# A change to a kernel

A Trainium2 kernel in raw Bass for eight cores. Each change is traced through the code before it is run; then its result is given, and at the end why.

## The inputs

From the reference program:

~~~python
D_MODEL = 1024
BATCH = 8
SEQ = 2048
DEPTH = 2
N_A = max(1, DEPTH // 2)
N_B = DEPTH - N_A
D_CONV = D_MODEL
CONV_K = 3
N_HEADS = 16
HEAD_DIM = D_MODEL // N_HEADS
D_ATTN = N_HEADS * HEAD_DIM
Q_BLOCK = 128
EPS = 1e-6
def setup_inputs(seed: int = 0) -> dict:
    key = jax.random.key(seed)
    ks = jax.random.split(key, 20)
    D = D_MODEL
    nrm = lambda k, shape, s: jax.random.normal(k, shape, jnp.float32) * s
    return {
        "x": nrm(ks[0], (BATCH, SEQ, D), 1.0),
        "c": nrm(ks[1], (BATCH, D), 1.0),
        "a_mod_w": nrm(ks[2], (N_A, D, 3 * D), 0.02),
        "a_mod_b": nrm(ks[3], (N_A, 3 * D), 0.01),
        "a_norm_g": 1.0 + nrm(ks[4], (N_A, D), 0.02),
        "a_w_in": nrm(ks[5], (N_A, D, 4 * D_CONV), D ** -0.5),
        "a_conv_w": nrm(ks[6], (N_A, CONV_K, D_CONV), CONV_K ** -0.5),
        "a_w_out": nrm(ks[7], (N_A, D_CONV, D), D_CONV ** -0.5),
        "kv_mod_w": nrm(ks[8], (D, 2 * D), 0.02),
        "kv_mod_b": nrm(ks[9], (2 * D,), 0.01),
        "kv_norm_g": 1.0 + nrm(ks[10], (D,), 0.02),
        "w_kv": nrm(ks[11], (D, 2 * D_ATTN), D ** -0.5),
        "b_mod_w": nrm(ks[12], (N_B, D, 3 * D), 0.02),
        "b_mod_b": nrm(ks[13], (N_B, 3 * D), 0.01),
        "b_norm_g": 1.0 + nrm(ks[14], (N_B, D), 0.02),
        "b_w_qz": nrm(ks[15], (N_B, D, 2 * D_ATTN), D ** -0.5),
        "b_w_out": nrm(ks[16], (N_B, D_ATTN, D), D_ATTN ** -0.5),
        "final_norm_g": 1.0 + nrm(ks[17], (D,), 0.02),
    }
~~~

## The kernel

This version passes the check below. Parts that the changes do not touch are left out, as marked.

~~~python
import contextlib
import numpy as np
import concourse.bass as bass
import concourse.mybir as mybir
from concourse.bass_utils import run_bass_kernel_spmd
F32 = mybir.dt.float32
BF16 = mybir.dt.bfloat16
AF = mybir.ActivationFunctionType
ALU = mybir.AluOpType
D = 1024
S = 2048
NB = 8
TT = 512
NTT = S // TT
EPS = 1e-6
NSTG = 4
ARENA = 44600
NX, NL, NZG = 5, 3, 6
GMA, GMKV, GMB = 0, 8, 16
GORDER = [3, 1, 2, 0]
EMAX = 2.0 ** 31
ZMAX = 2.0 ** 60
class Task:
    def __init__(self, kind, jh, tt=0, jo=0, nsteps=1, cost=0.0, bank=True, free_at=1, after=()):
        self.kind, self.jh, self.tt, self.jo = kind, jh, tt, jo
        self.nsteps, self.cost, self.bank, self.free_at = nsteps, cost, bank, free_at
        self.after = list(after)
        self.bank_free, self.at, self.done = None, {}, False
COUNTS = {
    ("prep", 0): ["prep", "prep"], ("prep", 1): ["b3", "b3", "b3"],
# ... lines 31 to 38 left out
FREED_BY = {"prep": "b3", "k": "kq", "q": "kq", "v": "vev", "z": "zb", "out": "xb", "fin": "ln"}
class Waits:
    def __init__(self, e):
        self.e, self.passed = e, {}
    def wait_ge(self, sem, value):
        if value > self.passed.get(sem.name, 0):
            self.passed[sem.name] = value
            self.e.wait_ge(sem, value)
def make_units():
    return [(jh, qt, b) for jh in range(8) for qt in range(4) for b in range(2 * qt + 1, -1, -1)]
class Plan:
    def __init__(self, units, counts):
        self.units = units
        self.cnt = dict(counts)
        n = len(units)
        self.pre, self.mid, self.tail = ({s: [] for s in range(-4, n + 2)} for _ in range(3))
        self.bg, self.inflight = [], []
        self.bank_busy, self.freed = False, None
        self.task, self.chain_of = {}, {}
        chain = 0
        self.queue_pair(0, -100)
        self.queue_pair(1, 6)
        for s in range(-4, n + 2):
            need = []
            if 0 <= s - 1 < n:
                jh, qt, b = units[s - 1]
                need.append(("v", jh, b // 2))
                self.chain_of[s - 1] = chain
                if b == 0:
                    need.append(("z", jh, qt))
                    self.ensure(need, self.pre[s])
                    self.end_chain(s, jh, qt)
                    chain += 1
            if s + 4 < n:
                jh, qt, b = units[s + 4]
                need += [("k", jh, b // 2), ("q", jh, qt)]
            self.ensure(need, self.pre[s])
            spent = 0.0
            for where in (self.mid[s], self.tail[s]):
                self.advance(where)
                if s == n + 1:
                    while self.bg or self.inflight:
                        self.start(s + 1000, where)
                        self.advance(where)
                elif spent == 0.0 or (self.bg and spent + self.bg[0][1].cost <= 1.9):
                    spent += self.start(s, where)
    def add(self, ready, task):
        self.bg.append([ready, task])
        self.task[(task.kind, task.jh, task.tt) + ((task.jo,) if task.kind == "out" else ())] = task
    def queue_pair(self, jh, ready):
        if jh == 0:
            self.add(ready, Task("prep", 0, nsteps=6, cost=1.9))
        for tt in range(NTT):
            self.add(ready, Task("k", jh, tt, nsteps=2, cost=1.7, after=[self.task[("prep", jh, 0)]] if tt == 0 else ()))
            self.add(ready, Task("q", jh, tt, nsteps=2, cost=1.7))
            self.add(ready, Task("v", jh, tt, nsteps=2, cost=1.8))
            self.add(ready, Task("z", jh, tt, nsteps=6, cost=1.7))
        if jh + 2 < 8:
            self.add(ready, Task("load", jh + 2, bank=False))
        if jh + 1 < 8:
            self.add(ready, Task("prep", jh + 1, nsteps=6, cost=1.9))
    def end_chain(self, s, jh, qt):
        if jh % 4 == 3:
            outs = [Task("out", jh // 4, qt, jo, nsteps=2, cost=0.9) for jo in range(8)]
            at = 0
            while at < len(self.bg) and self.bg[at][1].kind == "out":
                at += 1
            for k, t in enumerate(outs):
                self.bg.insert(at + k, [s + 1, t])
                self.task[("out", t.jh, qt, t.jo)] = t
            if jh == 3 and qt == 3:
                self.bg.insert(at + 8, [s + 1, Task("wo", 1, bank=False)])
            if jh == 7:
                self.bg.append([s + 1, Task("fin", jh, qt, nsteps=8, cost=0.5, free_at=4, after=outs)])
        if qt == 3 and jh + 2 < 8:
            self.queue_pair(jh + 2, s)
    def step(self, task, i, where):
        where.append((task, i))
        for name in COUNTS.get((task.kind, i), ()):
            self.cnt[name] = self.cnt.get(name, 0) + 1
            task.at[name] = self.cnt[name]
        if task.bank and i == task.free_at:
            self.freed = (FREED_BY[task.kind], task.at[FREED_BY[task.kind]])
            self.bank_busy = False
        if i == task.nsteps - 1:
            task.done = True
    def advance(self, where):
        for ent in list(self.inflight):
            self.step(ent[0], ent[1], where)
            ent[1] += 1
            if ent[0].done:
                self.inflight.remove(ent)
    def start(self, s, where):
        while self.bg and self.bg[0][0] <= s:
            t = self.bg[0][1]
            if (t.bank and self.bank_busy) or any(not a.done for a in t.after):
                return 0.0
            self.bg.pop(0)
            if t.bank:
                t.bank_free, self.bank_busy = self.freed, True
            self.step(t, 0, where)
            if not t.done:
                self.inflight.append([t, 1])
            if t.bank:
                return t.cost
        return 0.0
    def ensure(self, keys, where):
        while not all(k in self.task and self.task[k].done for k in keys):
            self.advance(where)
            self.start(10 ** 6, where)
def build_nc():
    nc = bass.Bass("TRN2", target_bir_lowering=False)
    dram = lambda name, shape, kind: nc.dram_tensor(name, shape, F32, kind=kind).ap()
# ... lines 152 to 161 left out
    with st:
        sb = lambda name, shape, dt: st.enter_context(nc.sbuf_tensor(name, shape, dt))
        xT = sb("xT_sb", [128, 8, S], F32)
        xn = sb("xn_sb", [128, 8, S], BF16)
        vecs = sb("vecs_sb", [128, 120], F32)
        mod = sb("mod_sb", [128, 64], F32)
        der = sb("der_sb", [128, 24], F32)
        derb = sb("derb_sb", [128, 24], BF16)
        shbc = sb("shbc_sb", [128, 8, 128], BF16)
        wch = sb("wch_sb", [128, 2, 8, 512], BF16)
        wo = sb("wo_sb", [128, 2, D], BF16)
# ... lines 173 to 175 left out
        ps = st.enter_context(nc.psum_tensor("ps", [128, 8, 512], F32))
# ... lines 177 to 199 left out
        Vt = cb_([2, 16, 128], BF16)
# ... lines 201 to 204 left out
        ez = cb_([1, TT], F32)[:, 0, :]
        zb = cb_([1, TT], F32)[:, 0, :]
        vbias = cb_([2, 128], F32)
        bias3 = cb_([2, 4], F32)
        nbz = cb_([2, 1], F32)
# ... lines 210 to 227 left out
        WCH = lambda k: wch[:, k] if k < 2 else wchX[:, k - 2]
        WO = lambda k: wo[:, k] if k < 2 else woX[:, k - 2]
        WOB = lambda k: wo[:, k] if k < 2 else woB[:, k - 2]
        U, SL, ONES = cst[:, 0, :], cst[:, 1, :], cst[:, 2, :]
        tl = lambda t: slice(t * TT, (t + 1) * TT)
        sem = lambda name: st.enter_context(nc.semaphore(name))
# ... lines 234 to 244 left out
        s_kq, s_ez, s_zb, s_zl, s_zs = sem("s_kq"), sem("s_ez"), sem("s_zb"), sem("s_zl"), sem("s_zs")
# ... lines 246 to 248 left out
        s_b3, s_fold, s_vev, s_xb, s_fx = sem("s_b3"), sem("s_fold"), sem("s_vev"), sem("s_xb"), sem("s_fx")
# ... lines 250 to 254 left out
        units = make_units()
        n = len(units)
        plan = Plan(units, {"sq": 64, "st": 64, "ln": 8, "rst": 8})
        c0_of = lambda u: max(0, 256 * (units[u][2] - 2 * units[u][1]))
        first = lambda u: units[u][2] == 2 * units[u][1] + 1
# ... lines 260 to 263 left out
            m_upto.append(m_upto[-1] + masked(u))
        gate = lambda jh, qt: zg[:, jh % NZG, tl(qt)]
        BG = ps[:, 7, :]
        its = [(jp, tt, jj) for jp in range(4) for tt in range(NTT) for jj in range(2)]
        xa_upto = lambda jp, tt: 8 * (4 * jp + tt)
        def loads_before(buf, j):
            return j // 4 + 1
        LOADS_A = {0: 2, 1: 2, 2: 2, 3: 2}
        def pool(e):
# ... lines 273 to 283 left out
            def load(src, srco, j, buf):
                for h in range(2):
                    e.dma_start(out=WCH(buf)[:, 4 * h:4 * h + 4, :], in_=src[j, :, 4 * h:4 * h + 4, :]).then_inc(s_w[buf], 16)
                e.dma_start(out=WO(buf), in_=srco[j]).then_inc(s_wo[buf], 16)
            load(wA_d, wAo_d, 0, 0)
            load(wA_d, wAo_d, 1, 1)
            def after_pair(jp):
                w.wait_ge(s_oA, xa_upto(jp + 1, 0))
                for jj in range(2):
                    j = 2 * jp + jj
                    if j + 4 < 8:
                        load(wA_d, wAo_d, j + 4, j % 4)
                    elif jp == 2:
                        load(wB_d, wBo_d, jj, jj)
# ... lines 298 to 311 left out
            def part(items):
                for t, i in items:
                    if t.kind == "load":
                        buf = t.jh % 2
                        w.wait_ge(s_pj, 16 * (t.jh - 1))
                        for h in range(2):
                            e.dma_start(out=wch[:, buf, 4 * h:4 * h + 4, :], in_=wB_d[t.jh, :, 4 * h:4 * h + 4, :]).then_inc(s_w[buf], 16)
                    elif t.kind == "wo":
                        w.wait_ge(s_out, 32)
                        for j in range(4):
                            e.dma_start(out=WOB(j), in_=wBo_d[4 + j]).then_inc(s_wob, 16)
                    elif t.kind == "z" and i == 2:
                        w.wait_ge(s_ez, t.at["ez"])
                        e.tensor_scalar(out=ez, in0=ez, scalar1=ZMAX, scalar2=None, op0=ALU.min).then_inc(s_zc, 1)
                    elif t.kind == "z" and i == 5:
                        w.wait_ge(s_zb, t.at["zb"])
                        w.wait_ge(s_zs, t.at["zs"])
                        if t.jh >= NZG:
                            w.wait_ge(s_out, 8 * (t.tt + 1))
                        e.tensor_tensor(out=gate(t.jh, t.tt), in0=zb, in1=ez, op=ALU.mult).then_inc(s_zg, 1)
            for s in range(-4, n + 2):
                part(plan.pre[s])
                part(plan.mid[s])
                part(plan.tail[s])
        def sync(e):
            w = Waits(e)
            def x_in(t):
                e.dma_start(out=xT[:, :, tl(t)], in_=xT_d[:, :, tl(t)]).then_inc(s_x[t], 16)
            e.dma_start(out=crep[:], in_=crep_d).then_inc(s_c, 16)
            e.dma_start(out=vecs[:], in_=vecs_d).then_inc(s_v, 16)
            x_in(0)
            for j in range(64):
                if j == 16:
                    for t in range(1, NTT):
                        x_in(t)
                if j >= NSTG:
                    w.wait_ge(s_red, j - NSTG + 1)
                e.dma_start(out=stage[:, j % NSTG, :], in_=modT_d[j]).then_inc(s_m[j % NSTG], 16)
            for s in range(-4, n + 2):
                for t, i in plan.pre[s] + plan.mid[s] + plan.tail[s]:
                    if t.kind == "fin" and i == 7:
                        w.wait_ge(s_fx, t.at["fx"])
                        e.dma_start(out=out_d[:, :, tl(t.tt)], in_=xT[:, :, tl(t.tt)]).then_inc(s_res, 16)
            w.wait_ge(s_res, 16 * NTT)
        def tensor(e):
            w = Waits(e)
            def stats(k0, cs, base, bank, src):
                for c in cs:
                    w.wait_ge(s_sq, base + c + 1)
                    e.matmul(ps[:, bank, :], lhsT=ONES, rhs=src[:, (k0 + c) % 3, :], start=(c == 0), stop=(c == 7)).then_inc(s_st, 1)
            def out_a(jp, tt, jos):
                r0 = (8 * jp + 2 * tt) % 4
# ... lines 364 to 425 left out
            def bank_free(t):
                if t.bank_free is not None:
                    w.wait_ge(freed_sem[t.bank_free[0]], t.bank_free[1])
                else:
                    w.wait_ge(s_ln, 8)
            def part(items):
                for t, i in items:
                    buf = t.jh % 2
                    if i == 0 and t.bank:
                        bank_free(t)
                    if t.kind == "prep" and i == 0:
                        w.wait_ge(s_w[buf], 32 * (LOADS_A[buf] + t.jh // 2 + 1))
                        w.wait_ge(s_der, 14)
                        for g in range(4):
                            for kc in range(8):
                                m = e.matmul(BG[:, g:g + 1], lhsT=wch[:, buf, kc, g * 128:(g + 1) * 128],
                                             rhs=derb[:, (8 if g < 2 else 16) + kc:(8 if g < 2 else 16) + kc + 1],
                                             start=(kc == 0), stop=(kc == 7))
                        m.then_inc(s_prep, 1)
                        for kc in range(8):
                            m = e.matmul(BG[:, 128:256], lhsT=shbc[:, kc, :], rhs=wch[:, buf, kc, 128:256], start=(kc == 0), stop=(kc == 7))
                        m.then_inc(s_prep, 1)
                    elif t.kind in ("k", "q", "z") and i == 0:
                        g = {"k": 0, "q": 2, "z": 3}[t.kind]
                        w.wait_ge(s_fold, 16 * (t.jh + 1))
                        w.wait_ge(s_xn, 32 + 8 * (t.tt + 1))
                        for kc in range(8):
                            m = e.matmul(BG, lhsT=wch[:, buf, kc, g * 128:(g + 1) * 128], rhs=xn[:, kc, tl(t.tt)],
                                         start=(kc == 0), stop=(kc == 7))
                        m.then_inc(s_pj, 1)
                    elif t.kind == "v" and i == 0:
                        w.wait_ge(s_fold, 16 * (t.jh + 1))
                        w.wait_ge(s_xn, 32 + 8 * (t.tt + 1))
                        for ii in range(4):
                            k0 = t.tt * TT + (ii // 2) * 256 + ii % 2
                            for kc in range(8):
                                m = e.matmul(BG[:, ii * 128:(ii + 1) * 128], lhsT=xn[:, kc, k0:k0 + 255:2],
                                             rhs=wch[:, buf, kc, 128:256], start=(kc == 0), stop=(kc == 7))
                        m.then_inc(s_pj, 1)
                    elif t.kind == "out" and i == 0:
                        if t.jh == 0:
                            for k in range(2):
                                w.wait_ge(s_wo[k], 16 * (LOADS_A[k] + 1))
                        w.wait_ge(s_wob, 32 if t.jh == 0 else 96)
                        w.wait_ge(s_oz, 4 * (4 * t.jh + 3) + t.tt + 1)
                        for j in range(4):
                            m = e.matmul(BG, lhsT=WOB(j)[:, t.jo * 128:(t.jo + 1) * 128], rhs=gate(4 * t.jh + j, t.tt),
                                         start=(j == 0), stop=(j == 3))
                        m.then_inc(s_out, 1)
                    elif t.kind == "fin" and i in (1, 2, 3):
                        base = 64 + 8 * t.tt
                        stats(base, {1: (0, 1, 2), 2: (3, 4, 5), 3: (6, 7)}[i], base, 7, sqF)
            for s in range(-4, n + 2):
                u = s
                if 0 <= u < n and not last(u):
                    w.wait_ge(s_P, u + 1)
                    for hh in range(2):
# ... lines 483 to 490 left out
                        i = e.matmul(ps[:, 4 + hh, c0_of(u):TT], lhsT=U, rhs=DLb[:, u % NL, hh, c0_of(u):TT], start=first(u), stop=True,
                                     skip_group_check=True)
                    i.then_inc(s_m1, 1)
                part(plan.pre[s])
                u = s - 1
                if 0 <= u < n:
                    jh, qt, b = units[u]
                    if first(u) and plan.chain_of[u] > 0:
                        w.wait_ge(s_oz, plan.chain_of[u])
                    w.wait_ge(s_A, u + 1)
                    w.wait_ge(s_vev, 4 * jh + b // 2 + 1)
                    for par in range(2):
                        for hh in range(2):
# ... lines 504 to 508 left out
                for par in range(2):
                    if 0 <= u < n:
                        jh, qt, b = units[u]
                        w.wait_ge(s_kq, 8 * jh + 2 * max(b // 2, qt) + 2)
                        if u > 0:
                            w.wait_ge(s_E, 2 * u - 1 + par)
                        for hh in range(2):
                            hs = slice(hh * 64, (hh + 1) * 64)
                            k0 = b * 256 + par
                            i = e.matmul(ps[:, 2 * par + hh, c0_of(u):TT], lhsT=kT[hs, jh % 2, k0:k0 + 255:2],
                                         rhs=qT[hs, jh % 2, qt * TT + c0_of(u):(qt + 1) * TT], start=True, stop=True)
                        i.then_inc(s_qk, 1)
                    part(plan.mid[s] if par == 0 else plan.tail[s])
        def scalar(e):
            w = Waits(e)
            def squares(k0, cs, tt, dst):
                for c in cs:
                    if k0 + c >= 3:
                        w.wait_ge(s_st, k0 + c - 2)
                    e.activation(out=dst[:, (k0 + c) % 3, :], in_=xT[:, c, tl(tt)], func=AF.Square).then_inc(s_sq, 1)
            def rsqrt(no, r):
                w.wait_ge(s_st, 8 * (no + 1))
                e.activation(out=r, in_=BG, func=AF.Ln, scale=1.0 / D, bias=EPS).then_inc(s_ln, 1)
                w.wait_ge(s_ln, no + 1)
                e.activation(out=r, in_=r, func=AF.Exp, scale=-0.5).then_inc(s_rst, 1)
            w.wait_ge(s_c, 16)
            e.activation(out=crep[:], in_=crep[:], func=AF.Silu).then_inc(s_silc, 1)
            w.wait_ge(s_x[0], 16)
            squares(0, range(8), 0, sq)
# ... lines 538 to 559 left out
            for tt in range(NTT):
                if tt == 0:
                    w.wait_ge(s_xa, xa_upto(4, 0))
                squares(32 + 8 * tt, range(8), tt, sq)
                w.wait_ge(s_xn, 32 + 8 * (tt - 1) if tt >= 2 else 32)
                rsqrt(4 + tt, rstd[:, tt % 2, :])
            def part(items):
                for t, i in items:
                    buf = t.jh % 2
                    if t.kind in ("k", "q") and i == 1:
                        g, dst = (0, kT) if t.kind == "k" else (2, qT)
                        w.wait_ge(s_pj, t.at["pj"])
                        w.wait_ge(s_b3, 3 * t.jh + 1)
                        if t.jh >= 2:
                            w.wait_ge(s_qk, 40 * (t.jh - 1))
                        e.activation(out=dst[:, buf, tl(t.tt)], in_=BG, func=AF.Identity, bias=bias3[:, buf, g:g + 1],
                                     scale=1.0).then_inc(s_kq, 1)
                    elif t.kind == "z" and i == 1:
                        w.wait_ge(s_pj, t.at["pj"])
                        w.wait_ge(s_b3, 3 * t.jh + 2)
                        if t.at["ez"] > 1:
                            w.wait_ge(s_zg, t.at["ez"] - 1)
                        e.activation(out=ez, in_=BG, func=AF.Exp, scale=-1.0, bias=nbz[:, buf, :]).then_inc(s_ez, 1)
                        e.activation(out=zb, in_=BG, func=AF.Identity, bias=bias3[:, buf, 3:4], scale=1.0).then_inc(s_zb, 1)
                    elif t.kind == "z" and i == 3:
                        w.wait_ge(s_zc, t.at["zc"])
                        e.activation(out=ez, in_=ez, func=AF.Ln, bias=1.0, scale=1.0).then_inc(s_zl, 1)
                    elif t.kind == "z" and i == 4:
                        w.wait_ge(s_zl, t.at["zl"])
                        e.activation(out=ez, in_=ez, func=AF.Exp, scale=-1.0).then_inc(s_zs, 1)
                    elif t.kind == "fin":
                        base = 64 + 8 * t.tt
                        if i == 0:
                            w.wait_ge(s_pj, 128)
                            w.wait_ge(s_xb, 32 + 8 * (t.tt + 1))
                            squares(base, (0, 1, 2), t.tt, sqF)
                        elif i == 1:
                            squares(base, (3, 4, 5), t.tt, sqF)
                        elif i == 2:
                            squares(base, (6, 7), t.tt, sqF)
                        elif i == 4:
                            if t.tt >= 2:
                                w.wait_ge(s_fx, 8 * (t.tt - 1))
                            rsqrt(8 + t.tt, rstdF[:, t.tt % 2, :])
            for s in range(-4, n + 2):
                u = s
                if 0 <= u < n:
                    c0 = c0_of(u)
                    w.wait_ge(s_m1, u + 1)
                    if u >= 2:
                        w.wait_ge(s_A, u - 1)
                    e.activation(out=Pb[:, u % 2, :, c0:TT], in_=ps[:, 4:6, c0:TT], func=AF.Exp, scale=-1.0).then_inc(s_P, 1)
                u = s + 1
                if 0 <= u < n:
                    c0 = c0_of(u)
                    w.wait_ge(s_D, u + 1)
                    e.activation(out=DLb[:, u % NL, :, c0:TT], in_=DLb[:, u % NL, :, c0:TT], func=AF.Ln, bias=1.0, scale=1.0).then_inc(s_L, 1)
                part(plan.pre[s])
                u = s + 3
                for par in range(2):
                    if 0 <= u < n:
                        c0 = c0_of(u)
                        w.wait_ge(s_qk, 2 * u + par + 1)
                        if u >= NX:
                            w.wait_ge(s_av, u - NX + 1)
                        e.activation(out=Xb[:, u % NX, par, :, c0:TT], in_=ps[:, 2 * par:2 * par + 2, c0:TT], func=AF.Exp,
                                     scale=0.125).then_inc(s_E, 1)
                    part(plan.mid[s] if par == 0 else plan.tail[s])
        def vector(e):
            w = Waits(e)
            reduced = [0]
# ... lines 631 to 643 left out
            def add_bias(g0, g1):
                w.wait_ge(s_red, 8 * g1)
                w.wait_ge(s_v, 16)
                e.tensor_tensor(out=mod[:, 8 * g0:8 * g1], in0=mod[:, 8 * g0:8 * g1], in1=vecs[:, 8 * g0:8 * g1], op=ALU.add).then_inc(s_mod, 1)
            def gmod(dst, scale_col, which):
                e.scalar_tensor_tensor(out=der[:, dst:dst + 8], in0=mod[:, scale_col:scale_col + 8], scalar=1.0,
                                       in1=vecs[:, 64 + 8 * which:72 + 8 * which], op0=ALU.add, op1=ALU.mult).then_inc(s_der, 1)
            def shift16(dst, shift_col):
                e.tensor_copy(out=derb[:, dst:dst + 8], in_=mod[:, shift_col:shift_col + 8]).then_inc(s_der, 1)
            def normalize(tt, no):
                w.wait_ge(s_rst, no + 1)
                for c in range(8):
                    e.tensor_tensor(out=xn[:, c, tl(tt)], in0=xT[:, c, tl(tt)], in1=rstd[:, tt % 2, :], op=ALU.mult).then_inc(s_xn, 1)
            def out_a(jp, tt, jos):
                for jo in jos:
                    w.wait_ge(s_oA, xa_upto(jp, tt) + jo + 1)
                    if jp > 0:
                        w.wait_ge(s_xa, xa_upto(jp - 1, tt) + jo + 1)
                    if jp == 0 and tt == 0 and jo == 0:
                        w.wait_ge(s_mod, 2)
                    e.scalar_tensor_tensor(out=xT[:, jo, tl(tt)], in0=ps[:, 6 + jo % 2, :], scalar=mod[:, 16 + jo:17 + jo],
                                           in1=xT[:, jo, tl(tt)], op0=ALU.mult, op1=ALU.add).then_inc(s_xa, 1)
# ... lines 666 to 730 left out
            for kc in range(8):
                e.tensor_copy(out=shbc[:, kc, :], in_=mod[:, 24 + kc:25 + kc].to_broadcast([128, 128])).then_inc(s_der, 1)
            w.wait_ge(s_g[0], 32)
            for tt in range(NTT):
                normalize(tt, 4 + tt)
            def part(items):
                for t, i in items:
                    buf = t.jh % 2
                    if t.kind == "prep" and i == 1:
                        w.wait_ge(s_prep, 2 * t.jh + 2)
                        if t.jh >= 2:
                            w.wait_ge(s_kq, 8 * (t.jh - 1))
                            w.wait_ge(s_zb, 4 * (t.jh - 1))
                            w.wait_ge(s_vev, 4 * (t.jh - 1))
                        e.tensor_copy(out=bias3[:, buf, :], in_=BG[:, 0:4]).then_inc(s_b3, 1)
                        w.wait_ge(s_b3, 3 * t.jh + 1)
                        e.tensor_scalar(out=nbz[:, buf, :], in0=bias3[:, buf, 3:4], scalar1=-1.0, scalar2=None, op0=ALU.mult).then_inc(s_b3, 1)
                        e.tensor_copy(out=vbias[:, buf, :], in_=BG[:, 128:256]).then_inc(s_b3, 1)
                    elif t.kind == "prep" and i in (2, 3, 4, 5):
                        w.wait_ge(s_prep, 2 * t.jh + 2)
                        for (c0, c1, gm) in ((0, 256, GMKV), (256, 512, GMB)):
                            for kc in (2 * i - 4, 2 * i - 3):
                                e.tensor_scalar(out=wch[:, buf, kc, c0:c1], in0=wch[:, buf, kc, c0:c1], scalar1=der[:, gm + kc:gm + kc + 1],
                                                scalar2=None, op0=ALU.mult).then_inc(s_fold, 1)
                    elif t.kind == "v" and i == 1:
                        w.wait_ge(s_pj, t.at["pj"])
                        w.wait_ge(s_b3, 3 * t.jh + 3)
                        if t.jh >= 2:
                            w.wait_ge(s_av, 20 * (t.jh - 1))
                        e.tensor_tensor(out=Vt[:, buf, 4 * t.tt:4 * t.tt + 4, :], in0=BG.rearrange("p (a b) -> p a b", a=4),
                                        in1=vbias[:, buf, None, :].to_broadcast([128, 4, 128]), op=ALU.add).then_inc(s_vev, 1)
                    elif t.kind == "out" and i == 1:
                        w.wait_ge(s_out, t.at["out"])
                        if t.jh > 0:
                            w.wait_ge(s_xb, 8 * t.tt + t.jo + 1)
                        e.scalar_tensor_tensor(out=xT[:, t.jo, tl(t.tt)], in0=BG, scalar=mod[:, 56 + t.jo:57 + t.jo],
                                               in1=xT[:, t.jo, tl(t.tt)], op0=ALU.mult, op1=ALU.add).then_inc(s_xb, 1)
                    elif t.kind == "fin" and i in (5, 6, 7):
                        w.wait_ge(s_rst, t.at["rst"])
                        for c in {5: (0, 1, 2), 6: (3, 4, 5), 7: (6, 7)}[i]:
                            w.wait_ge(s_sq, 64 + 8 * (t.tt + 1))
                            e.scalar_tensor_tensor(out=xT[:, c, tl(t.tt)], in0=xT[:, c, tl(t.tt)], scalar=vecs[:, 88 + c:89 + c],
                                                   in1=rstdF[:, t.tt % 2, :], op0=ALU.mult, op1=ALU.mult).then_inc(s_fx, 1)
            w.wait_ge(s_cst, 5)
            for s in range(-4, n + 2):
                u = s + 2
                pair = 0 <= u < n
                if pair:
                    c0 = c0_of(u)
                    X, F = Xb[:, u % NX, :, :, c0:TT], DLb[:, u % NL, :, c0:TT]
                    if u >= NL:
                        w.wait_ge(s_m1, u - 1)
                    w.wait_ge(s_E, 2 * u + 2)
                    e.tensor_scalar(out=X, in0=X, scalar1=EMAX, scalar2=None, op0=ALU.min).then_inc(s_min, 1)
                part(plan.pre[s])
                part(plan.mid[s])
                if pair:
                    w.wait_ge(s_min, u + 1)
                    if masked(u):
                        Xd = Xb[:, u % NX, :, :, c0:c0 + 256]
                        e.tensor_tensor(out=Xd, in0=Xd, in1=mask[:, :, None, :].to_broadcast([128, 2, 2, 256]), op=ALU.mult).then_inc(s_M, 1)
                        w.wait_ge(s_M, m_upto[u + 1])
                    e.tensor_scalar(out=F, in0=X[:, 0], scalar1=1.0, scalar2=None, op0=ALU.add).then_inc(s_F, 1)
                if 0 <= s < n:
                    c0s = c0_of(s)
# ... lines 796 to 799 left out
                if pair:
                    w.wait_ge(s_F, u + 1)
                    e.tensor_tensor(out=X[:, 1], in0=X[:, 1], in1=F, op=ALU.mult).then_inc(s_T, 1)
                part(plan.tail[s])
                if pair:
                    w.wait_ge(s_T, u + 1)
                    e.tensor_tensor(out=F, in0=X[:, 1], in1=X[:, 0], op=ALU.add).then_inc(s_D, 1)
                u = s - 1
                if 0 <= u < n and last(u):
                    jh, qt, b = units[u]
                    w.wait_ge(s_av, u + 1)
                    w.wait_ge(s_zg, 4 * jh + qt + 1)
                    e.tensor_tensor(out=gate(jh, qt), in0=ps[:, 6, :], in1=gate(jh, qt), op=ALU.mult).then_inc(s_oz, 1)
        with nc.Block() as block:
            block.tensor(tensor)
# ... lines 815 to 860 left out
~~~

## The check

Each version is built for the chip and then run in the instruction-level simulator with its race detector on. The run must end, and the outputs must be finite and agree with the reference within bounds. A version can fail by a data race, a semaphore race, a deadlock, NaN or inf, wrong values, a read of memory that it has not written, or a refusal by the build. The simulator fills memory that was never written with NaN and refuses most reads of bytes that still belong to an earlier tile.

## Change 1, to the kernel above

~~~diff
--- before.py
+++ after.py
@@ -21,10 +21,10 @@
 EMAX = 2.0 ** 31
 ZMAX = 2.0 ** 60
 class Task:
-    def __init__(self, kind, jh, tt=0, jo=0, nsteps=1, cost=0.0, bank=True, free_at=1, after=()):
+    def __init__(self, kind, jh, tt=0, jo=0, nsteps=1, bank=True, free_at=1, after=()):
         self.kind, self.jh, self.tt, self.jo = kind, jh, tt, jo
-        self.nsteps, self.cost, self.bank, self.free_at = nsteps, cost, bank, free_at
-        self.after = list(after)
+        self.nsteps, self.bank, self.free_at = nsteps, bank, free_at
+        self.after, self.bankno = list(after), 7
         self.bank_free, self.at, self.done = None, {}, False
 COUNTS = {
     ("prep", 0): ["prep", "prep"], ("prep", 1): ["b3", "b3", "b3"],
@@ -51,14 +51,17 @@
         self.units = units
         self.cnt = dict(counts)
         n = len(units)
-        self.pre, self.mid, self.tail = ({s: [] for s in range(-4, n + 2)} for _ in range(3))
-        self.bg, self.inflight = [], []
+        self.first, self.early, self.second, self.main = ({s: [] for s in range(-4, n + 2)} for _ in range(4))
+        self.front = []
+        self.queue, self.outs, self.inflight = [], [], []
         self.bank_busy, self.freed = False, None
         self.task, self.chain_of = {}, {}
+        self.queue_pair(0, -100)
+        self.front_part()
+        self.queue_pair(1, -100)
         chain = 0
-        self.queue_pair(0, -100)
-        self.queue_pair(1, 6)
         for s in range(-4, n + 2):
+            self.advance(self.first[s])
             need = []
             if 0 <= s - 1 < n:
                 jh, qt, b = units[s - 1]
@@ -66,50 +69,75 @@
                 self.chain_of[s - 1] = chain
                 if b == 0:
                     need.append(("z", jh, qt))
-                    self.ensure(need, self.pre[s])
-                    self.end_chain(s, jh, qt)
-                    chain += 1
             if s + 4 < n:
                 jh, qt, b = units[s + 4]
                 need += [("k", jh, b // 2), ("q", jh, qt)]
-            self.ensure(need, self.pre[s])
-            spent = 0.0
-            for where in (self.mid[s], self.tail[s]):
-                self.advance(where)
-                if s == n + 1:
-                    while self.bg or self.inflight:
-                        self.start(s + 1000, where)
-                        self.advance(where)
-                elif spent == 0.0 or (self.bg and spent + self.bg[0][1].cost <= 1.9):
-                    spent += self.start(s, where)
+            self.ensure(need, self.first[s])
+            if 0 <= s - 1 < n and b_is_last(units[s - 1]):
+                self.end_chain(s, *units[s - 1][:2])
+                chain += 1
+            if self.outs and self.outs[0][0] <= s:
+                self.start(self.outs, s, self.early[s])
+            self.advance(self.second[s])
+            if self.queue and self.queue[0][0] <= s:
+                self.start(self.queue, s, self.main[s])
+            else:
+                self.start(self.outs, s, self.main[s])
+        where = self.main[n + 1]
+        while self.queue or self.outs or self.inflight:
+            self.start(self.outs, 10 ** 6, where)
+            self.start(self.queue, 10 ** 6, where)
+            self.advance(where)
     def add(self, ready, task):
-        self.bg.append([ready, task])
-        self.task[(task.kind, task.jh, task.tt) + ((task.jo,) if task.kind == "out" else ())] = task
+        self.queue.append([ready, task])
+        self.task[(task.kind, task.jh, task.tt)] = task
     def queue_pair(self, jh, ready):
         if jh == 0:
-            self.add(ready, Task("prep", 0, nsteps=6, cost=1.9))
+            self.add(ready, Task("prep", 0, nsteps=6))
         for tt in range(NTT):
-            self.add(ready, Task("k", jh, tt, nsteps=2, cost=1.7, after=[self.task[("prep", jh, 0)]] if tt == 0 else ()))
-            self.add(ready, Task("q", jh, tt, nsteps=2, cost=1.7))
-            self.add(ready, Task("v", jh, tt, nsteps=2, cost=1.8))
-            self.add(ready, Task("z", jh, tt, nsteps=6, cost=1.7))
+            self.add(ready, Task("k", jh, tt, nsteps=2, after=[self.task[("prep", jh, 0)]] if tt == 0 else ()))
+            self.add(ready, Task("q", jh, tt, nsteps=2))
+            self.add(ready, Task("v", jh, tt, nsteps=2))
+            self.add(ready, Task("z", jh, tt, nsteps=6))
         if jh + 2 < 8:
             self.add(ready, Task("load", jh + 2, bank=False))
         if jh + 1 < 8:
-            self.add(ready, Task("prep", jh + 1, nsteps=6, cost=1.9))
+            self.add(ready, Task("prep", jh + 1, nsteps=6))
+    def front_part(self):
+        self.start(self.queue, 0, self.front)
+        while not self.task[("prep", 0, 0)].done:
+            self.advance(self.front)
+        tasks = [t for _, t in self.queue if t.kind in "kqvz"]
+        self.queue = [e for e in self.queue if e[1] not in tasks]
+        freed = [self.freed] * 6
+        for i, t in enumerate(tasks):
+            t.bankno = i % 6
+            t.bank_free = freed[i % 6]
+            self.step(t, 0, self.front)
+            self.inflight.append([t, 1 - 4])
+            for ent in list(self.inflight):
+                if ent[1] > 0:
+                    self.step(ent[0], ent[1], self.front)
+                    if ent[1] == 1:
+                        freed[ent[0].bankno] = self.freed
+                ent[1] += 1
+                if ent[0].done:
+                    self.inflight.remove(ent)
+        while self.inflight:
+            for ent in list(self.inflight):
+                if ent[1] > 0:
+                    self.step(ent[0], ent[1], self.front)
+                ent[1] += 1
+                if ent[0].done:
+                    self.inflight.remove(ent)
     def end_chain(self, s, jh, qt):
         if jh % 4 == 3:
-            outs = [Task("out", jh // 4, qt, jo, nsteps=2, cost=0.9) for jo in range(8)]
-            at = 0
-            while at < len(self.bg) and self.bg[at][1].kind == "out":
-                at += 1
-            for k, t in enumerate(outs):
-                self.bg.insert(at + k, [s + 1, t])
-                self.task[("out", t.jh, qt, t.jo)] = t
+            outs = [Task("out", jh // 4, qt, jo, nsteps=2) for jo in range(8)]
+            self.outs += [[s + 1, t] for t in outs]
             if jh == 3 and qt == 3:
-                self.bg.insert(at + 8, [s + 1, Task("wo", 1, bank=False)])
+                self.outs.append([s + 1, Task("wo", 1, bank=False, after=outs)])
             if jh == 7:
-                self.bg.append([s + 1, Task("fin", jh, qt, nsteps=8, cost=0.5, free_at=4, after=outs)])
+                self.outs.append([s + 1, Task("fin", jh, qt, nsteps=8, free_at=4, after=outs)])
         if qt == 3 and jh + 2 < 8:
             self.queue_pair(jh + 2, s)
     def step(self, task, i, where):
@@ -128,24 +156,25 @@
             ent[1] += 1
             if ent[0].done:
                 self.inflight.remove(ent)
-    def start(self, s, where):
-        while self.bg and self.bg[0][0] <= s:
-            t = self.bg[0][1]
+    def start(self, queue, s, where):
+        while queue and queue[0][0] <= s:
+            t = queue[0][1]
             if (t.bank and self.bank_busy) or any(not a.done for a in t.after):
-                return 0.0
-            self.bg.pop(0)
+                return
+            queue.pop(0)
             if t.bank:
                 t.bank_free, self.bank_busy = self.freed, True
             self.step(t, 0, where)
             if not t.done:
                 self.inflight.append([t, 1])
             if t.bank:
-                return t.cost
-        return 0.0
+                return
     def ensure(self, keys, where):
         while not all(k in self.task and self.task[k].done for k in keys):
             self.advance(where)
-            self.start(10 ** 6, where)
+            self.start(self.queue, 10 ** 6, where)
+def b_is_last(unit):
+    return unit[2] == 0
 def build_nc():
     nc = bass.Bass("TRN2", target_bir_lowering=False)
     dram = lambda name, shape, kind: nc.dram_tensor(name, shape, F32, kind=kind).ap()
@@ -264,6 +293,7 @@
             m_upto.append(m_upto[-1] + masked(u))
         gate = lambda jh, qt: zg[:, jh % NZG, tl(qt)]
         BG = ps[:, 7, :]
+        bank = lambda t: ps[:, t.bankno, :]
         its = [(jp, tt, jj) for jp in range(4) for tt in range(NTT) for jj in range(2)]
         xa_upto = lambda jp, tt: 8 * (4 * jp + tt)
         def loads_before(buf, j):
@@ -329,10 +359,12 @@
                         if t.jh >= NZG:
                             w.wait_ge(s_out, 8 * (t.tt + 1))
                         e.tensor_tensor(out=gate(t.jh, t.tt), in0=zb, in1=ez, op=ALU.mult).then_inc(s_zg, 1)
+            part(plan.front)
             for s in range(-4, n + 2):
-                part(plan.pre[s])
-                part(plan.mid[s])
-                part(plan.tail[s])
+                part(plan.first[s])
+                part(plan.early[s])
+                part(plan.second[s])
+                part(plan.main[s])
         def sync(e):
             w = Waits(e)
             def x_in(t):
@@ -348,7 +380,7 @@
                     w.wait_ge(s_red, j - NSTG + 1)
                 e.dma_start(out=stage[:, j % NSTG, :], in_=modT_d[j]).then_inc(s_m[j % NSTG], 16)
             for s in range(-4, n + 2):
-                for t, i in plan.pre[s] + plan.mid[s] + plan.tail[s]:
+                for t, i in plan.first[s] + plan.second[s] + plan.main[s]:
                     if t.kind == "fin" and i == 7:
                         w.wait_ge(s_fx, t.at["fx"])
                         e.dma_start(out=out_d[:, :, tl(t.tt)], in_=xT[:, :, tl(t.tt)]).then_inc(s_res, 16)
@@ -438,19 +470,19 @@
                         w.wait_ge(s_der, 14)
                         for g in range(4):
                             for kc in range(8):
-                                m = e.matmul(BG[:, g:g + 1], lhsT=wch[:, buf, kc, g * 128:(g + 1) * 128],
+                                m = e.matmul(bank(t)[:, g:g + 1], lhsT=wch[:, buf, kc, g * 128:(g + 1) * 128],
                                              rhs=derb[:, (8 if g < 2 else 16) + kc:(8 if g < 2 else 16) + kc + 1],
                                              start=(kc == 0), stop=(kc == 7))
                         m.then_inc(s_prep, 1)
                         for kc in range(8):
-                            m = e.matmul(BG[:, 128:256], lhsT=shbc[:, kc, :], rhs=wch[:, buf, kc, 128:256], start=(kc == 0), stop=(kc == 7))
+                            m = e.matmul(bank(t)[:, 128:256], lhsT=shbc[:, kc, :], rhs=wch[:, buf, kc, 128:256], start=(kc == 0), stop=(kc == 7))
                         m.then_inc(s_prep, 1)
                     elif t.kind in ("k", "q", "z") and i == 0:
                         g = {"k": 0, "q": 2, "z": 3}[t.kind]
                         w.wait_ge(s_fold, 16 * (t.jh + 1))
                         w.wait_ge(s_xn, 32 + 8 * (t.tt + 1))
                         for kc in range(8):
-                            m = e.matmul(BG, lhsT=wch[:, buf, kc, g * 128:(g + 1) * 128], rhs=xn[:, kc, tl(t.tt)],
+                            m = e.matmul(bank(t), lhsT=wch[:, buf, kc, g * 128:(g + 1) * 128], rhs=xn[:, kc, tl(t.tt)],
                                          start=(kc == 0), stop=(kc == 7))
                         m.then_inc(s_pj, 1)
                     elif t.kind == "v" and i == 0:
@@ -459,7 +491,7 @@
                         for ii in range(4):
                             k0 = t.tt * TT + (ii // 2) * 256 + ii % 2
                             for kc in range(8):
-                                m = e.matmul(BG[:, ii * 128:(ii + 1) * 128], lhsT=xn[:, kc, k0:k0 + 255:2],
+                                m = e.matmul(bank(t)[:, ii * 128:(ii + 1) * 128], lhsT=xn[:, kc, k0:k0 + 255:2],
                                              rhs=wch[:, buf, kc, 128:256], start=(kc == 0), stop=(kc == 7))
                         m.then_inc(s_pj, 1)
                     elif t.kind == "out" and i == 0:
@@ -469,13 +501,16 @@
                         w.wait_ge(s_wob, 32 if t.jh == 0 else 96)
                         w.wait_ge(s_oz, 4 * (4 * t.jh + 3) + t.tt + 1)
                         for j in range(4):
-                            m = e.matmul(BG, lhsT=WOB(j)[:, t.jo * 128:(t.jo + 1) * 128], rhs=gate(4 * t.jh + j, t.tt),
+                            m = e.matmul(bank(t), lhsT=WOB(j)[:, t.jo * 128:(t.jo + 1) * 128], rhs=gate(4 * t.jh + j, t.tt),
                                          start=(j == 0), stop=(j == 3))
                         m.then_inc(s_out, 1)
                     elif t.kind == "fin" and i in (1, 2, 3):
                         base = 64 + 8 * t.tt
                         stats(base, {1: (0, 1, 2), 2: (3, 4, 5), 3: (6, 7)}[i], base, 7, sqF)
+            part(plan.front)
             for s in range(-4, n + 2):
+                part(plan.first[s])
+                part(plan.early[s])
                 u = s
                 if 0 <= u < n and not last(u):
                     w.wait_ge(s_P, u + 1)
@@ -491,7 +526,7 @@
                         i = e.matmul(ps[:, 4 + hh, c0_of(u):TT], lhsT=U, rhs=DLb[:, u % NL, hh, c0_of(u):TT], start=first(u), stop=True,
                                      skip_group_check=True)
                     i.then_inc(s_m1, 1)
-                part(plan.pre[s])
+                part(plan.second[s])
                 u = s - 1
                 if 0 <= u < n:
                     jh, qt, b = units[u]
@@ -518,7 +553,8 @@
                             i = e.matmul(ps[:, 2 * par + hh, c0_of(u):TT], lhsT=kT[hs, jh % 2, k0:k0 + 255:2],
                                          rhs=qT[hs, jh % 2, qt * TT + c0_of(u):(qt + 1) * TT], start=True, stop=True)
                         i.then_inc(s_qk, 1)
-                    part(plan.mid[s] if par == 0 else plan.tail[s])
+                    if par == 0:
+                        part(plan.main[s])
         def scalar(e):
             w = Waits(e)
             def squares(k0, cs, tt, dst):
@@ -572,15 +608,15 @@
                         w.wait_ge(s_b3, 3 * t.jh + 1)
                         if t.jh >= 2:
                             w.wait_ge(s_qk, 40 * (t.jh - 1))
-                        e.activation(out=dst[:, buf, tl(t.tt)], in_=BG, func=AF.Identity, bias=bias3[:, buf, g:g + 1],
+                        e.activation(out=dst[:, buf, tl(t.tt)], in_=bank(t), func=AF.Identity, bias=bias3[:, buf, g:g + 1],
                                      scale=1.0).then_inc(s_kq, 1)
                     elif t.kind == "z" and i == 1:
                         w.wait_ge(s_pj, t.at["pj"])
                         w.wait_ge(s_b3, 3 * t.jh + 2)
                         if t.at["ez"] > 1:
                             w.wait_ge(s_zg, t.at["ez"] - 1)
-                        e.activation(out=ez, in_=BG, func=AF.Exp, scale=-1.0, bias=nbz[:, buf, :]).then_inc(s_ez, 1)
-                        e.activation(out=zb, in_=BG, func=AF.Identity, bias=bias3[:, buf, 3:4], scale=1.0).then_inc(s_zb, 1)
+                        e.activation(out=ez, in_=bank(t), func=AF.Exp, scale=-1.0, bias=nbz[:, buf, :]).then_inc(s_ez, 1)
+                        e.activation(out=zb, in_=bank(t), func=AF.Identity, bias=bias3[:, buf, 3:4], scale=1.0).then_inc(s_zb, 1)
                     elif t.kind == "z" and i == 3:
                         w.wait_ge(s_zc, t.at["zc"])
                         e.activation(out=ez, in_=ez, func=AF.Ln, bias=1.0, scale=1.0).then_inc(s_zl, 1)
@@ -601,6 +637,7 @@
                             if t.tt >= 2:
                                 w.wait_ge(s_fx, 8 * (t.tt - 1))
                             rsqrt(8 + t.tt, rstdF[:, t.tt % 2, :])
+            part(plan.front)
             for s in range(-4, n + 2):
                 u = s
                 if 0 <= u < n:
@@ -614,7 +651,8 @@
                     c0 = c0_of(u)
                     w.wait_ge(s_D, u + 1)
                     e.activation(out=DLb[:, u % NL, :, c0:TT], in_=DLb[:, u % NL, :, c0:TT], func=AF.Ln, bias=1.0, scale=1.0).then_inc(s_L, 1)
-                part(plan.pre[s])
+                part(plan.first[s])
+                part(plan.early[s])
                 u = s + 3
                 for par in range(2):
                     if 0 <= u < n:
@@ -624,7 +662,8 @@
                             w.wait_ge(s_av, u - NX + 1)
                         e.activation(out=Xb[:, u % NX, par, :, c0:TT], in_=ps[:, 2 * par:2 * par + 2, c0:TT], func=AF.Exp,
                                      scale=0.125).then_inc(s_E, 1)
-                    part(plan.mid[s] if par == 0 else plan.tail[s])
+                part(plan.second[s])
+                part(plan.main[s])
         def vector(e):
             w = Waits(e)
             reduced = [0]
@@ -742,10 +781,10 @@
                             w.wait_ge(s_kq, 8 * (t.jh - 1))
                             w.wait_ge(s_zb, 4 * (t.jh - 1))
                             w.wait_ge(s_vev, 4 * (t.jh - 1))
-                        e.tensor_copy(out=bias3[:, buf, :], in_=BG[:, 0:4]).then_inc(s_b3, 1)
+                        e.tensor_copy(out=bias3[:, buf, :], in_=bank(t)[:, 0:4]).then_inc(s_b3, 1)
                         w.wait_ge(s_b3, 3 * t.jh + 1)
                         e.tensor_scalar(out=nbz[:, buf, :], in0=bias3[:, buf, 3:4], scalar1=-1.0, scalar2=None, op0=ALU.mult).then_inc(s_b3, 1)
-                        e.tensor_copy(out=vbias[:, buf, :], in_=BG[:, 128:256]).then_inc(s_b3, 1)
+                        e.tensor_copy(out=vbias[:, buf, :], in_=bank(t)[:, 128:256]).then_inc(s_b3, 1)
                     elif t.kind == "prep" and i in (2, 3, 4, 5):
                         w.wait_ge(s_prep, 2 * t.jh + 2)
                         for (c0, c1, gm) in ((0, 256, GMKV), (256, 512, GMB)):
@@ -757,13 +796,13 @@
                         w.wait_ge(s_b3, 3 * t.jh + 3)
                         if t.jh >= 2:
                             w.wait_ge(s_av, 20 * (t.jh - 1))
-                        e.tensor_tensor(out=Vt[:, buf, 4 * t.tt:4 * t.tt + 4, :], in0=BG.rearrange("p (a b) -> p a b", a=4),
+                        e.tensor_tensor(out=Vt[:, buf, 4 * t.tt:4 * t.tt + 4, :], in0=bank(t).rearrange("p (a b) -> p a b", a=4),
                                         in1=vbias[:, buf, None, :].to_broadcast([128, 4, 128]), op=ALU.add).then_inc(s_vev, 1)
                     elif t.kind == "out" and i == 1:
                         w.wait_ge(s_out, t.at["out"])
                         if t.jh > 0:
                             w.wait_ge(s_xb, 8 * t.tt + t.jo + 1)
-                        e.scalar_tensor_tensor(out=xT[:, t.jo, tl(t.tt)], in0=BG, scalar=mod[:, 56 + t.jo:57 + t.jo],
+                        e.scalar_tensor_tensor(out=xT[:, t.jo, tl(t.tt)], in0=bank(t), scalar=mod[:, 56 + t.jo:57 + t.jo],
                                                in1=xT[:, t.jo, tl(t.tt)], op0=ALU.mult, op1=ALU.add).then_inc(s_xb, 1)
                     elif t.kind == "fin" and i in (5, 6, 7):
                         w.wait_ge(s_rst, t.at["rst"])
@@ -772,6 +811,7 @@
                             e.scalar_tensor_tensor(out=xT[:, c, tl(t.tt)], in0=xT[:, c, tl(t.tt)], scalar=vecs[:, 88 + c:89 + c],
                                                    in1=rstdF[:, t.tt % 2, :], op0=ALU.mult, op1=ALU.mult).then_inc(s_fx, 1)
             w.wait_ge(s_cst, 5)
+            part(plan.front)
             for s in range(-4, n + 2):
                 u = s + 2
                 pair = 0 <= u < n
@@ -782,8 +822,8 @@
                         w.wait_ge(s_m1, u - 1)
                     w.wait_ge(s_E, 2 * u + 2)
                     e.tensor_scalar(out=X, in0=X, scalar1=EMAX, scalar2=None, op0=ALU.min).then_inc(s_min, 1)
-                part(plan.pre[s])
-                part(plan.mid[s])
+                part(plan.first[s])
+                part(plan.early[s])
                 if pair:
                     w.wait_ge(s_min, u + 1)
                     if masked(u):
@@ -800,7 +840,8 @@
                 if pair:
                     w.wait_ge(s_F, u + 1)
                     e.tensor_tensor(out=X[:, 1], in0=X[:, 1], in1=F, op=ALU.mult).then_inc(s_T, 1)
-                part(plan.tail[s])
+                part(plan.second[s])
+                part(plan.main[s])
                 if pair:
                     w.wait_ge(s_T, u + 1)
                     e.tensor_tensor(out=F, in0=X[:, 1], in1=X[:, 0], op=ALU.add).then_inc(s_D, 1)
~~~

### Trace

1. The hunks in order.
   - `Task` loses `cost` and gains `bankno = 7`.
   - `Plan` replaces `pre/mid/tail` with `first/early/second/main` plus a `front` list; `outs` gets its own queue.
   - `front_part` gives the k, q, v, z tasks of pair 0 the banks `i % 6`, with a per-bank `freed` list.
   - `end_chain`, `start` and `ensure` work on two queues.
   - `bank = lambda t: ps[:, t.bankno, :]` replaces `BG` in the prep, k, q, v, z and out accesses.
   - gpsimd plays front, then first, early, second, main.
   - sync reads first, second and main.
   - tensor plays front before the loop, first and early before the U/SL matmuls, second before AV, and main after QK par 0.
   - scalar plays front, first and early before E, then second and main after both E.
   - vector plays front after `s_cst`, first and early after the min, second and main after T.

2. Plan, front numbering. `queue_pair(0, -100)` queues prep 0, sixteen k/q/v/z tasks, load 2 and prep 1. `front_part` starts prep 0 on bank 7 and advances it until done, so `self.freed = ("b3", 3)`. The tasks then get these banks: k0 0, q0 1, v0 2, z0 3, k1 4, q1 5, v1 0, z1 1, k2 2, q2 3, v2 4, z2 5, k3 0, q3 1, v3 2, z3 3. The k and q reads count s_kq: k0 1, q0 2, k1 3, q1 4, k2 5, q2 6, k3 7, q3 8.

3. When does a read step fall? An entry is appended with -3 and raised each trip, so task i runs step 1 in trip i+4. There `if ent[1] == 1: freed[ent[0].bankno] = self.freed` sets the bank's release, and the next user of the bank is task i+6. For i=6 (v1, bank 0) the release is k0's ("kq", 1), set in trip 4. For i=15 (z3, bank 3) it is q2's ("kq", 6), set in trip 13. Reuse inside the front is ordered by `w.wait_ge(freed_sem[t.bank_free[0]], t.bank_free[1])`.

4. Are banks 0 to 5 free of phase A when the front begins? Prep 0 has no bank_free, so tensor waits `s_ln, 8`. The scalar squares behind that count wait `s_xa, xa_upto(4, 0)` = 128, so the residual of every phase A output has been added. The first six front tasks wait s_b3 3 as well. Which banks phase A's input projections use is in left-out lines; every such projection feeds an output counted in those 128.

5. Do the front steps deadlock among themselves? z0 (i=3) has step 1 in trip 7, 2 in 8, 3 in 9, 4 in 10 and 5 in 11. z1 step 1 is in trip 11 and waits `s_zg` 1, which gpsimd produces from z0 step 5; that needs s_zs 1 from scalar's trip 10, earlier in scalar's program. The chain closes for z2 and z3 the same way. Vector's v0 waits s_pj and s_b3 3, both earlier.

6. Now the boundary from front to loop on tensor. The last front matmul group is z3; its waits are s_kq 6 through bank 3, s_fold 16 and s_xn 64. The reads of k3, q3, v3 and z3 are steps with no tensor work. At s = -4, `first`: nothing is in flight; `ensure` for unit 0 asks for ("k",0,0) and ("q",0,0), both done, so `first[-4]` is empty. `early[-4]` is empty (no outs), and `second[-4]` is empty. U/SL and AV are skipped for negative u.

7. QK at s = -4. The unit index is set in left-out lines 504 to 508; `ensure` prepares `units[s + 4]`, and scalar's E takes s+3, so u = 0 here: `units[0]` = (0, 0, 1). The printed waits are `w.wait_ge(s_kq, 8 * jh + 2 * max(b // 2, qt) + 2)` = 2, and `if u > 0` skips s_E. For par 0 the writes go to `ps[:, 2 * par + hh, c0_of(u):TT]`, c0 = max(0, 256*(1-0)) = 256, thus columns 256 to 511 of banks 0 and 1.

8. Is the read of k3 ordered before that write? Bank 0 was last written by k3's matmuls and is read whole by scalar: `e.activation(out=dst[:, buf, tl(t.tt)], in_=bank(t), ...).then_inc(s_kq, 1)`, raising s_kq to 7. Tensor has waited for at most 6. Could some other passed semaphore imply 7? s_b3, s_fold and s_xn come from vector before any front v step, and all their values precede k3's projection. The z3 bank release is kq 6, which precedes k3's read in scalar's program. s_zb was passed at most for z1, through q3's release ("zb", 2). Nothing implies kq 7 or 8.

9. The same for bank 1: q3 is read under s_kq 8, and QK par 0, hh 1 writes it after s_kq ≥ 2. Tensor issuing QK after z3's matmuls orders only tensor against itself, not scalar's read. The PSUM page of the Trainium skill says two engines on the same bank and quadrant at once raise an error and are not arbitrated, so a semaphore is needed per bank.

10. Does the first entry of main close it? `main[-4]` comes after par 0: it starts load 2 and prep 1. Prep 1's release is `self.freed`, the last one set in the drain: z3's ("zb", 4). That wait on tensor covers k3, q3 and z3 on scalar, but it stands after the writes to banks 0 and 1. Par 1 then writes bank 2, which v3 left to vector's read (s_vev 4); s_zb 4 does not imply s_vev 4 by any printed wait. So bank 2 is open as well, bank 3 closed.

11. Was this wait needed in the earlier text? There, projections lived in `BG`, bank 7 only, and banks 0 to 3 belonged to QK and E alone from the end of phase A. The s_kq wait served kT and qT, not a bank. The new sharing adds a use without changing the QK waits.

12. How likely is an overlap in time? k3's scalar read can be delayed: in program order scalar first runs z1's steps and z2's step 1, which waits `s_zg` 2 from gpsimd. Tensor, done with z3, needs nothing of this. Even if the read usually came first, no semaphore makes it so.

13. Banks 4 and 5: the last front users are v2 and z2 (i=10, 11). The first U matmul comes after QK 0, E, D and L. By then vector, in its own order, has finished its front before D, and scalar its front before L, so those reads are ordered through L. These close.

14. Later order, briefly. Out step 0 in `early[s+1]` waits s_oz, incremented by vector at the end of step s: closed. Sync omits `early`, but a fin's step 7 comes only from advance into first, second or main: closed. Tensor's main waits on reads that other engines do in second of the same step, before their main: no cycle seen. After `s_zb` 4, bank 7 is ordered by its chain of releases.

15. Weighing. The forecast is a data race in PSUM: QK of unit 0 writes banks 0 and 1 while scalar's reads of k3 and q3 are ordered by nothing, with bank 2 and v3 alike. It holds on every schedule as a missing order and is met at the first loop step. Wrong values could be a consequence, but the race detector would report the race first. The remaining doubt is the left-out lines 504 to 508, which the diff does not touch.

Verdict before the run: it fails with a data race (chance of passing: 4 in 100).

### Result

The version failed with a data race.

~~~text
PsumBankConflict: PSUM bank conflict (core 0): PE WRITE(ps) and the earlier Activation READ(ps) both use PSUM bank 0, partitions 0-31, and nothing orders them: the earlier instruction is Activation instruction #194 and engine PE is only synchronized with Activation instructions through #190.
Prior Instruction I-7770 : ACT Activation out=[dt.bfloat16@scratch_sb_set+13824:[[44600, 128], [1, 512]]] in=[dt.float32@ps_set:[[4096, 128], [1, 512]], dt.float32@scratch_sb_set+22272:[[22300, 128], [1, 1]], 1, 0] func=ActivationFunctionType.Identity  update:S[s_kq]++1
Current Instruction I-2298 :  PE Matmult out=[dt.float32@ps_set+256:[[4096, 128], [1, 256]]] in=[dt.bfloat16@scratch_sb_set+16640:[[44600, 64], [1, 256]], dt.bfloat16@scratch_sb_set+12544:[[44600, 64], [2, 128]]] start_tensor_calc=True stop_tensor_calc=True tile_size=(64, 128) tile_position=(0, 0) 
~~~

## Trying a fix

Steps 8 to 10 already find this: Activation #194 is k3's read of bank 0, and #190 is q2's, the s_kq 6 of z3's release. PE matmult I-2298 is unit 0's QK. Tensor needs s_kq 8, s_vev 4 and s_zb 4 before QK takes banks 0 to 3.

~~~diff
--- before.py
+++ after.py
@@ -509,4 +509,7 @@
                         stats(base, {1: (0, 1, 2), 2: (3, 4, 5), 3: (6, 7)}[i], base, 7, sqF)
             part(plan.front)
+            w.wait_ge(s_kq, 8)
+            w.wait_ge(s_vev, 4)
+            w.wait_ge(s_zb, 4)
             for s in range(-4, n + 2):
                 part(plan.first[s])
~~~

The three counts cover every front read of banks 0 to 5; the Exp read of z3 precedes its s_zb increment on scalar. All sixteen projections are issued before the waits, and the front steps of scalar, vector and gpsimd need nothing later from tensor, so no cycle arises. No count changes. The remaining risk is a fault behind this one, in the two-queue order or a left-out line; the printed order of early, second and main appears sound. Chance of passing: 88 in 100.

The patched version passed the check.

The run confirms that the three waits remove the reported conflict and that nothing else fails; it was not run on a chip. The patch cures the fault, keeps the whole change and gives up the overlap of QK par 0 with the reads of v3 and z3. "Tensor needs s_kq 8" is too strong: z3's `then_inc(s_zb, 1)` follows k3 and q3 in scalar's program, so `s_zb, 4` already covers it. No run tested the waits one by one.

## Why change 1 failed

The deciding rule, that two engines sharing a PSUM bank and quadrant must be ordered whatever columns they touch, comes from the message and the Trainium skill's PSUM page. By that page a chip does not arbitrate such an overlap: it raises an error and may return wrong data. That timing is not run. The kernel before the change kept the k, q, v and z projections in `BG`, bank 7, apart from QK's banks.

The trace in hindsight. The forecast was right. Steps 7 to 9 decided it.

False, none harming the result: step 1, "`ensure` work on two queues": it starts only `self.queue`. Step 12, "needs nothing of this": tensor's kq 6 follows z1's steps 1 and 3 in scalar's order; z1's step 4 and z2's step 1 remain uncovered.

Step 13's order through L rests on left-out lines before the U matmul, step 4 on left-out phase A, and step 7 on left-out lines for u. The message bears step 7 out: the current instruction writes at `ps_set+256`, column 256 of bank 0, while PE is synchronized with Activation only through #190.

Step 10's second fault, bank 2 read by v3, follows from the printed lines but no run shows it alone; the patched version closes it with `s_vev, 4`.

To carry over. When a prologue borrows PSUM banks that a later loop writes, find each bank's last reader and check that the loop's first writer is ordered after that read, by the read's own semaphore count or by any wait that implies it; a wait that protects the SBUF operands for an earlier tile does not cover the bank.
